# A change to a kernel

A Trainium2 kernel in Tile. Each change is traced through the code before it is run; then its result is given, and at the end why.

## The inputs

From the reference program:

~~~python
D_MODEL = 1024
BATCH = 1
SEQ = 512
DEPTH = 2
GRID_W = 64
CTX_LEN = 256
N_BRANCH = 4
BR_W = 384
S5_GROUP = 16
S5_GROUPS = BR_W // S5_GROUP
S5_STATE = 64
S5_DT_MIN = 1e-3
S5_DT_MAX = 1e-1
SGU_CHUNK = 128
SGU_HEADS = 6
SSD_HEADS = 6
SSD_HEAD_DIM = BR_W // SSD_HEADS
SSD_GROUPS = 2
SSD_STATE = 64
SSD_CHUNK = 128
SSD_CONV = 3
SSD_GN = SSD_GROUPS * SSD_STATE
SSD_CONV_CH = BR_W + 2 * SSD_GN
SSD_DT_MIN = 1e-3
SSD_DT_MAX = 1e-1
MLA_HEADS = 6
MLA_NOPE = 64
MLA_ROPE = 32
MLA_V = 64
MLA_QK = MLA_NOPE + MLA_ROPE
MLA_Q_LORA = 384
MLA_KV_LORA = 256
ATTN_BLOCK = 128
ROPE_BASE = 10000.0
ROPE_PAIRS_AXIS = MLA_ROPE // 4
FFN_HIDDEN = int(math.ceil(8 * D_MODEL / 3 / 256)) * 256
IN_SIZES = (BR_W, 2 * BR_W, BR_W + SSD_CONV_CH + 2 * SSD_HEADS, MLA_Q_LORA + MLA_KV_LORA + MLA_ROPE, N_BRANCH * D_MODEL)
IN_W = sum(IN_SIZES)
kernel_name = 'hybrid_s5_sgu_ssd_mla_prefix_dit'
~~~

The reference program's inputs, by name, type and shape:

~~~text
x: float32 [1, 512, 1024]
c: float32 [1, 1024]
ctx: float32 [1, 256, 1024]
c_ctx: float32 [1024]
w_ada: float32 [2, 1024, 6144]
b_ada: float32 [2, 6144]
norm1_g: float32 [2, 1024]
norm2_g: float32 [2, 1024]
w_in: float32 [2, 1024, 6956]
s5_a_re: float32 [2, 2, 24, 64]
s5_a_im: float32 [2, 2, 24, 64]
s5_b_re: float32 [2, 2, 24, 64, 16]
s5_b_im: float32 [2, 2, 24, 64, 16]
s5_c_re: float32 [2, 2, 24, 16, 64]
s5_c_im: float32 [2, 2, 24, 16, 64]
s5_log_dt: float32 [2, 2, 24]
s5_d: float32 [2, 384]
s5_w_glu: float32 [2, 384, 384]
sgu_ln_g: float32 [2, 384]
sgu_ln_b: float32 [2, 384]
sgu_w_s: float32 [2, 6, 128, 128]
sgu_b_s: float32 [2, 6, 128]
ssd_conv_w: float32 [2, 3, 640]
ssd_conv_b: float32 [2, 640]
ssd_a_log: float32 [2, 2, 6]
ssd_dt_bias: float32 [2, 2, 6]
ssd_d: float32 [2, 6]
ssd_norm_g: float32 [2, 384]
mla_q_a_norm: float32 [2, 384]
mla_w_uq: float32 [2, 384, 576]
mla_kv_a_norm: float32 [2, 256]
mla_w_ukv: float32 [2, 256, 768]
mla_q_norm: float32 [2, 96]
mla_k_norm: float32 [2, 96]
w_branch: float32 [2, 4, 384, 1024]
w_out: float32 [2, 1024, 1024]
w_ffn_in: float32 [2, 1024, 5632]
w_ffn_out: float32 [2, 2816, 1024]
~~~

## The kernel

This version passes the check below. Parts that the changes do not touch are left out, as marked.

~~~python
from contextlib import ExitStack
import numpy as np
import concourse.bass as bass
import concourse.tile as tile
from concourse import mybir
from concourse._compat import with_exitstack
F32 = mybir.dt.float32
F32R = mybir.dt.float32r
I32 = mybir.dt.int32
AF = mybir.ActivationFunctionType
ALU = mybir.AluOpType
AX = mybir.AxisListType
PSUM = bass.MemoryType.PSUM
DRAM = bass.MemoryType.DRAM
P = 128
D = 1024
KD = D // P
SEQ = 512
CTX = 256
TOK = CTX + SEQ
DEPTH = 2
BR = 384
NB = TOK // P
LAT = (CTX, SEQ, 0)
CTXS = (0, CTX, 1)
GELU_C = 0.7978845608028654
GELU_A = 0.044715
HID = 2816
C_S5 = 0
C_SGU_U = 384
C_SGU_V = 768
C_Z = 1152
C_XBC = 1536
C_DT = 2176
C_CQ = 2188
C_CKV = 2572
C_KR = 2828
C_GATE = 2860
K_ID, K_TU, K_TL, K_SL, K_SU, K_COS, K_SIN, K_ID16 = 0, 128, 256, 384, 512, 640, 704, 768
K_N = 784
# ... lines 41 to 56 left out
class Net:
    def __init__(s, ctx, tc, t, out):
        s.tc, s.nc, s.t, s.out = tc, tc.nc, t, out
        pool = lambda name, bufs, space=None: ctx.enter_context(
            tc.tile_pool(name=name, bufs=bufs, **({"space": space} if space else {})))
        s.cp = pool("const", 1)
        s.lp = pool("lay", 1)
        s.lp2 = pool("lay2", 2)
        s.wp = pool("w", 3)
        s.rp = pool("raw", 2)
        s.hp = pool("h", 16)
        s.gp = pool("g", 23)
        s.sp = pool("stage", 4)
        s.scp = pool("sc", 6)
        s.typ = pool("ty", 24)
        s.pacc = pool("pacc", 3, PSUM)
        s.pb1 = pool("pb1", 3, PSUM)
        s.pb2 = pool("pb2", 1, PSUM)
        s.dr = pool("dr", 1, DRAM)
        s.dma = s.nc.sync
        s.n = 0
    def nm(s, base):
        s.n += 1
        return f"{base}{s.n}"
    def tap(s, name, ap):
        pass
    def g(s, shape=None, dt=F32):
        return s.gp.tile(shape or [P, TOK], dt, tag="g", name=s.nm("g"))
    def h(s):
        return s.hp.tile([P, TOK], F32R, tag="h", name=s.nm("h"))
    def sc(s, shape=None):
        return s.scp.tile(shape or [P, 512], F32, tag="sc", name=s.nm("sc"))
    def st(s, shape=None):
        return s.sp.tile(shape or [P, TOK], F32, tag="st", name=s.nm("st"))
    def ty(s, shape):
        return s.typ.tile(shape, F32, tag="ty", name=s.nm("ty"))
    def acc(s):
        return s.pacc.tile([P, 512], F32, tag="acc", name=s.nm("acc"))
    def b1(s, shape=None):
        return s.pb1.tile(shape or [P, 512], F32, tag="b1", name=s.nm("b1"))
    def b2(s, shape=None):
        return s.pb2.tile(shape or [P, 1024], F32, tag="b2", name=s.nm("b2"))
    def dram(s, name, shape):
        return s.dr.tile(shape, F32, tag=name, name=name)
    def keep(s, name, shape, dt=F32, pool=None):
        return (pool or s.lp).tile(shape, dt, tag=name, name=s.nm(name))
    def act(s, out, x, f=AF.Copy, scale=1.0, bias=0.0, accum=None):
        kw = {} if accum is None else {"accum_out": accum}
        if f == AF.Copy and isinstance(scale, float) and scale == 1.0:
            s.nc.scalar.copy(out=out, in_=x)
        else:
            s.nc.scalar.activation(out=out, in_=x, func=f, scale=scale, bias=bias, **kw)
    def tt(s, out, a, b, op, e=None):
        (e or s.nc.vector).tensor_tensor(out=out, in0=a, in1=b, op=op)
    def mul(s, out, a, b, e=None):
        s.tt(out, a, b, ALU.mult, e)
    def add(s, out, a, b, e=None):
        s.tt(out, a, b, ALU.add, e)
    def sub(s, out, a, b, e=None):
        s.tt(out, a, b, ALU.subtract, e)
    def stt(s, out, a, sc, b, op0, op1):
        s.nc.vector.scalar_tensor_tensor(out=out, in0=a, scalar=sc, in1=b, op0=op0, op1=op1)
    def ts(s, out, a, s1, s2=None, op0=ALU.mult, op1=None, e=None):
        kw = {"op1": op1} if op1 is not None else {}
        (e or s.nc.vector).tensor_scalar(out=out, in0=a, scalar1=s1, scalar2=s2, op0=op0, **kw)
    def mm(s, out, l, r, start=True, stop=True):
        s.nc.tensor.matmul(out=out, lhsT=l, rhs=r, start=start, stop=stop)
    def tr(s, out, x):
        k = x.shape[0]
        s.nc.tensor.transpose(out, x, s.ident[:k, :k])
    def split(s, hi, lo, x, e=None):
        s.act(hi, x)
        s.sub(lo, x, hi.bitcast(F32), e or s.nc.gpsimd)
    def rsqrt(s, y, x):
        shape = list(x.shape)
        hx, t = s.ty(shape), s.ty(shape)
        s.ts(y.bitcast(I32), x.bitcast(I32), -0.5, float(0x5F3759DF), ALU.mult, ALU.add)
        s.ts(hx, x, -0.5)
        for _ in range(3):
            s.mul(t, y, y)
            s.mul(t, t, hx)
            s.stt(y, t, 1.5, y, ALU.add, ALU.mult)
    def exp(s, y, x):
        shape = list(x.shape)
        k, r, z, f = (s.ty(shape) for _ in range(4))
        s.ts(k, x, 1.4426950408889634, 12582912.0, ALU.mult, ALU.add)
        s.ts(k, k, 12582912.0, None, ALU.subtract)
        s.stt(r, k, -0.693359375, x, ALU.mult, ALU.add)
        s.stt(r, k, 2.12194440e-4, r, ALU.mult, ALU.add)
        s.ts(f, x, -87.3, None, ALU.is_ge)
        s.ts(k, k, -126.0, 127.0, ALU.max, ALU.min)
        s.ts(k, k, 127.0, 8388608.0, ALU.add, ALU.mult)
        s.ts(z.bitcast(I32), k, 1.0, None, ALU.mult)
        s.mul(f, f, z)
        s.ts(y, r, 1.9875691500e-4)
        for c in (1.3981999507e-3, 8.3334519073e-3, 4.1665795894e-2, 1.6666665459e-1, 5.0000001201e-1):
            s.stt(y, y, c, r, ALU.add, ALU.mult)
        s.stt(y, y, 1.0, r, ALU.add, ALU.mult)
        s.stt(y, y, 1.0, f, ALU.add, ALU.mult)
# ... lines 156 to 180 left out
        for o, a, b, lo, hi in ((sn, p, q, -0.5, 1.5), (cs, q, p, -1.5, 0.5)):
# ... lines 182 to 189 left out
    def tok_rsqrt(s, sq, nb, mul, eps):
        ps = s.b1()
        for b in range(nb):
            s.mm(ps[:, b * P:(b + 1) * P], sq[:, b * P:(b + 1) * P], s.ones)
        x, r = s.ty([P, nb]), s.ty([P, nb])
        s.ts(x, ps[:, 0:nb * P:P], mul, eps, ALU.mult, ALU.add)
        s.rsqrt(r, x)
        return r
    def bcast_tok(s, r, nb):
        dg = s.sc()
        for b in range(nb):
            s.ts(dg[:, b * P:(b + 1) * P], s.ident, r[:, b:b + 1])
        ps = s.b1()
        s.mm(ps[:, :nb * P], s.ones, dg[:, :nb * P])
        return ps
    def setup(s):
        t = s.t
        k = s.cp.tile([P, K_N], F32, tag="k", name="k")
        s.dma.dma_start(out=k, in_=t["consts"])
        s.k = k
        s.ident = k[:, K_ID:K_ID + P]
        s.ones = s.cp.tile([P, P], F32, tag="ones", name="ones")
        s.nc.vector.memset(s.ones, 1.0)
    def params(s, l):
        t, q = s.t, {}
        rows = s.sc([P, P])
        at, names = 0, {}
        for name, n, ap in (
            ("b_ada", 48, t["b_ada"][l]), ("n1", 8, t["norm1_g"][l]), ("n2", 8, t["norm2_g"][l]),
            ("cw", 15, t["ssd_conv_w"][l]), ("cb", 5, t["ssd_conv_b"][l]), ("ng", 3, t["ssd_norm_g"][l]),
            ("qa", 3, t["mla_q_a_norm"][l]), ("kva", 2, t["mla_kv_a_norm"][l]),
        ):
            if len(ap.shape) == 2:
                ap = ap.rearrange("a (n f) -> (a n) f", f=P)
            else:
                ap = ap.rearrange("(n f) -> n f", f=P)
            s.dma.dma_start(out=rows[at:at + n, :], in_=ap)
            names[name] = (at, n)
            at += n
        ps = s.b1()
        s.tr(ps[:, :at], rows[:at, :])
        prm = s.keep("prm", [P, at], pool=s.lp2)
        s.act(prm, ps[:, :at])
        for name, (a, n) in names.items():
            q[name] = prm[:, a:a + n]
        hc = s.keep("hc", [P, 20], pool=s.lp2)
        s.ts(hc, prm[:, names["cw"][0]:names["cw"][0] + 20], 0.5)
        q["cw"], q["cb"] = hc[:, 0:15], hc[:, 15:20]
        def bc(name, ap, n):
            v = s.keep(name, [P, n])
            s.dma.dma_start(out=v, in_=ap.partition_broadcast(P))
            return v
        q["lng"], q["lnb"] = bc("lng", t["sgu_ln_g"][l], BR), bc("lnb", t["sgu_ln_b"][l], BR)
        q["alog"] = bc("alog", t["ssd_a_log"][l].rearrange("a b -> (a b)"), 12)
        q["dtb"] = bc("dtb", t["ssd_dt_bias"][l].rearrange("a b -> (a b)"), 12)
        q["qn"], q["kn"] = bc("qn", t["mla_q_norm"][l], 96), bc("kn", t["mla_k_norm"][l], 96)
        bs = s.keep("bs", [P, 3, P])
        dd = s.keep("dd", [P, 3])
        for j in range(2):
            rows_ = slice(64 * j, 64 * j + 64)
            s.dma.dma_start(out=bs[rows_], in_=t["sgu_b_s"][l].rearrange("(c j) t -> j c t", j=2)[j].partition_broadcast(64))
            s.dma.dma_start(out=dd[rows_], in_=t["ssd_d"][l].rearrange("(c j) -> j c", j=2)[j].partition_broadcast(64),)
        q["bs"], q["dd"] = bs, dd
        return q
    def cond(s):
        t = s.t
        rows = s.sc([16, P])
        s.dma.dma_start(out=rows[0:8, :], in_=t["c"].rearrange("o (n f) -> (o n) f", f=P))
        s.dma.dma_start(out=rows[8:16, :], in_=t["c_ctx"].rearrange("(n f) -> n f", f=P))
        ps = s.b1()
# ... lines 260 to 263 left out
        cT = s.cp.tile([P, KD, 32], F32, tag="cT", name="cT")
# ... lines 265 to 268 left out
    def ada_start(s, l, q):
        return {"l": l, "q": q, "m": s.keep("mod", [P, 48, 2], pool=s.lp2), "f": {}}
    def ada_chunk(s, a, i):
        raw = s.rp.tile([P, KD, 256], F32, tag="raw", name=s.nm("raw"))
        s.dma.dma_start(out=raw, in_=s.t["w_ada"][a["l"]][:, 256 * i:256 * i + 256].rearrange("(k p) f -> p k f", p=P))
        ps = s.b1()
        for k in range(KD):
            j = 32 * (k % 4)
            s.mm(ps[j:j + 32, :256], s.cT[:, k, :], raw[:, k, :], start=k < 4, stop=k >= 4)
        part = s.sc([P, 256])
        s.act(part, ps[:, :256])
        p2 = s.b1([P, 2, 4, 32])
        for b in range(2):
            s.tr(p2[:, b], part[:, b * P:(b + 1) * P])
        m = a["m"]
        s.nc.vector.tensor_reduce(out=m[:, 2 * i:2 * i + 2, :], in_=p2[:, :, :, 0:2].rearrange("p b j v -> p b v j"),
                                  axis=AX.X, op=ALU.add)
        s.add(m[:, 2 * i:2 * i + 2, :], m[:, 2 * i:2 * i + 2, :],
              a["q"]["b_ada"][:, 2 * i:2 * i + 2].unsqueeze(2).to_broadcast([P, 2, 2]))
        if i % 4 == 3:
            s.ada_part(a, i // 4)
# ... lines 290 to 304 left out
    def load_x(s):
        xs = [s.g() for _ in range(KD)]
        at = 0
        for src, n in ((s.t["ctx"], 2), (s.t["x"], 4)):
            for i in range(0, n, 2):
                raw = s.rp.tile([P, 2, D], F32, tag="raw", name=s.nm("raw"))
# ... lines 311 to 318 left out
    def vcopy(s, out, x):
        s.nc.vector.tensor_copy(out=out, in_=x)
    def spill(s, d, x):
        s.dma.dma_start(out=d, in_=x)
    def norm_mod(s, xs, gs, sh, segs):
        hh, hl = [s.h() for _ in range(KD)], [s.h() for _ in range(KD)]
        for off, n, v in segs:
            sl = slice(off, off + n)
            a = s.sc()
            for k in range(KD):
                if k == 0:
                    s.act(a[:, :n], xs[k][:, sl], AF.Square)
                else:
                    q = s.sc()
                    s.act(q[:, :n], xs[k][:, sl], AF.Square)
                    s.add(a[:, :n], a[:, :n], q[:, :n])
            rb = s.bcast_tok(s.tok_rsqrt(a, n // P, 1.0 / D, 1e-6), n // P)
            for k in range(KD):
                x, u = s.sc(), s.sc()
                s.mul(x[:, :n], xs[k][:, sl], rb[:, :n])
                g, b = gs[:, k, v:v + 1], sh[:, k, v:v + 1]
                s.act(hh[k][:, sl], x[:, :n], AF.Identity, scale=g, bias=b)
                s.ts(u[:, :n], x[:, :n], g, b, ALU.mult, ALU.add)
                s.sub(hl[k][:, sl], u[:, :n], hh[k][:, sl].bitcast(F32), s.nc.gpsimd)
        return hh, hl
    def weights(s, ap, c0, width, kt=KD, step=P):
        for c in range(c0, c0 + width, 2 * step):
            w = min(2 * step, c0 + width - c)
            raw = s.rp.tile([P, kt, w], F32, tag="raw", name=s.nm("raw"))
            s.dma.dma_start(out=raw, in_=ap[:, c:c + w].rearrange("(k p) f -> p k f", p=P))
            for o in range(0, w, step):
                yield s.wsplit(raw[:, :, o:o + min(step, w - o)])
    def wsplit(s, raw):
        sh = list(raw.shape)
        hi = s.wp.tile(sh, F32R, tag="whi", name=s.nm("whi"))
        lo = s.wp.tile(sh, F32R, tag="wlo", name=s.nm("wlo"))
        s.split(hi, lo, raw)
        return hi, lo, sh[2]
    def mm3(s, out, terms):
        n = len(terms)
        for i, (lh, ll, rh, rl) in enumerate(terms):
            s.mm(out, lh, rl, start=i == 0, stop=False)
            s.mm(out, lh, rh, start=False, stop=False)
            s.mm(out, ll, rh, start=False, stop=i == n - 1)
    def proj(s, w, rh, rl, segs, cb):
        hi, lo, m = w
        for off, n, v in segs:
            ps = s.acc()
            sl = slice(off, off + n)
            s.mm3(ps[:m, :n], [(hi[:, k, :], lo[:, k, :], rh[k][:, sl], rl[k][:, sl]) for k in range(hi.shape[1])])
            cb(ps[:m, :n], off, n, v)
    def gelu2(s, out, x):
        n = x.shape[-1]
        m = x.shape[0]
        q = s.sc()[:m, :n]
        s.act(q, x, AF.Square)
        s.stt(q, q, 1.0 / GELU_A, x, ALU.add, ALU.mult)
        s.act(q, q, AF.Tanh, scale=GELU_C * GELU_A)
        s.stt(out, q, 1.0, x, ALU.add, ALU.mult)
    def sgu_prep(s, l):
        raw = s.g([P, 6, P])
        s.dma.dma_start(out=raw, in_=s.t["sgu_w_s"][l].rearrange("h t s -> t h s"))
        wsT = s.keep("wsT", [P, 6, P])
        ps = s.b2([P, 8, P])
        for h in range(6):
            s.tr(ps[:, h, :], raw[:, h, :])
        s.act(wsT, ps[:, 0:6, :])
        return wsT
    def sgu(s, q, wsT, u, v, segs, yd):
        tbs = [b for off, n, _ in segs for b in range(off // P, (off + n) // P)]
        nb = len(tbs)
# ... lines 390 to 411 left out
        for c in range(3):
            y = s.st()
            for off, n, _ in segs:
# ... lines 415 to 424 left out
                s.spill(yd[c][:, off:off + n], y[:, off:off + n])
    def mla(s, l, q, xd, kd, segs, yd):
        t = s.t
        allsegs = [LAT, CTXS]
        eps = 1e-6
        for part, nk in (("q", 3), ("kv", 2)):
            w_ap = t["mla_w_uq"][l] if part == "q" else t["mla_w_ukv"][l]
            nw = 576 if part == "q" else 768
            g_a = q["qa"] if part == "q" else q["kva"]
            wh, wl = [], []
            for k in range(nk):
                raw = s.st([P, nw])
                s.dma.dma_start(out=raw, in_=w_ap[k * P:(k + 1) * P, :])
                hi, lo = s.g([P, nw], F32R), s.g([P, nw], F32R)
                s.act(hi, raw, AF.Copy, scale=g_a[:, k:k + 1])
                s.stt(lo, raw, g_a[:, k:k + 1], hi.bitcast(F32), ALU.mult, ALU.subtract)
                wh.append(hi)
                wl.append(lo)
            psegs = segs if part == "q" else allsegs
            xh, xl = [], []
            sq = {off: s.sc() for off, n, _ in psegs}
            for k in range(nk):
                x = s.st()
                hi, lo = s.g(None, F32R), s.g(None, F32R)
                for off, n, _ in psegs:
                    sl = slice(off, off + n)
                    s.dma.dma_start(out=x[:, sl], in_=xd[(0 if part == "q" else 3) + k][:, sl])
                    s.split(hi[:, sl], lo[:, sl], x[:, sl])
                    if k == 0:
                        s.act(sq[off][:, :n], x[:, sl], AF.Square)
                    else:
                        z = s.sc()
                        s.act(z[:, :n], x[:, sl], AF.Square)
                        s.add(sq[off][:, :n], sq[off][:, :n], z[:, :n])
                xh.append(hi)
                xl.append(lo)
            for off, n, v in psegs:
                r = s.tok_rsqrt(sq[off], n // P, 1.0 / (nk * P), eps)
                for b0 in range(0, n // P, 2):
                    s.mla_pair(part, q, kd, off, off // P + b0, b0, r[:, b0:b0 + 2], nk, nw, xh, xl, wh, wl)
# ... lines 465 to 470 left out
        tiles = []
# ... lines 472 to 521 left out
    def mla_alloc(s, segs):
        s.mla_q = {b: s.g([P, 6, P]) for off, n, _ in segs for b in range(off // P, (off + n) // P)}
        s.mla_k = {b: s.g([P, 6, P]) for b in range(NB)}
        vp = [s.g([P, 2, 6, 64]) for _ in range(NB // 2)]
        s.mla_v = {b: vp[b // 2][:, b % 2] for b in range(NB)}
    def attend(s, segs, yd):
        scale = 96.0 ** -0.5
        for c in range(3):
            for off, n, _ in segs:
                keys = list(range(NB)) if off == CTX else list(range(CTX // P))
                nk, nq = len(keys), n // P
                o = s.b1()
                for h2 in range(2):
                    h = 2 * c + h2
                    pr = []
                    for b in range(nq):
                        tb = off // P + b
                        ps = s.b2([P, 8, P])
                        for j, kb in enumerate(keys):
                            s.mm(ps[:, j, :], s.mla_q[tb][:96, h, :], s.mla_k[kb][:96, h, :])
                        nm, su, ri = s.ty([P, 1]), s.ty([P, 1]), s.ty([P, 1])
                        s.nc.vector.tensor_reduce(out=nm, in_=ps[:, 0:nk, :], axis=AX.XY, op=ALU.max)
                        s.ts(nm, nm, -scale)
                        p = s.g([P, 6, P])
                        s.act(p[:, 0:nk, :], ps[:, 0:nk, :], AF.Exp, scale=scale, bias=nm, accum=su)
                        s.nc.vector.reciprocal(out=ri, in_=su)
                        s.ts(p[:, 0:nk, :], p[:, 0:nk, :], ri)
                        pr.append(p)
                    for j, kb in enumerate(keys):
                        ps = s.b1()
                        for b in range(nq):
                            s.tr(ps[:, b * P:(b + 1) * P], pr[b][:, j, :])
                        pt = s.sc()
                        (s.act if j % 2 else s.vcopy)(pt[:, :n], ps[:, :n])
                        s.mm(o[64 * h2:64 * h2 + 64, :n], s.mla_v[kb][:, h, :], pt[:, :n], start=j == 0, stop=j == nk - 1)
                y = s.st()
                s.act(y[:, :n], o[:, :n])
                s.spill(yd[c][:, off:off + n], y[:, :n])
    def ssd(s, l, q, zd, xd, kd, segs, yd):
        allsegs = [LAT, CTXS]
        gp = s.nc.gpsimd
        full = len(segs) == 2
# ... lines 564 to 566 left out
        dt, dA, ex = s.keep("ssdt", [P, NB, 12]), s.keep("ssda", [P, NB, 12]), s.keep("ssex", [P, 3, NB, 12])
# ... lines 568 to 573 left out
        ps = s.b1([P, 3, NB * 12])
# ... lines 575 to 639 left out
        for b in act:
# ... lines 641 to 652 left out
            for d in range(2):
# ... lines 654 to 675 left out
                s.mul(e, e, gm[:, d].unsqueeze(2).to_broadcast([P, 2, 3, P]))
                pd.append(e.rearrange("p g h l -> p (g h) l"))
            py = s.b1()
            for c in range(3):
                o = py[:, c * P:(c + 1) * P]
                if yoff is not None:
                    s.mm(o, yoff[:, 2 * c:2 * c + 2, :].rearrange("p h e -> p (h e)"), s.ident, stop=False)
                for d in range(2):
# ... lines 684 to 689 left out
        for off, n, _ in segs:
            sl = slice(off, off + n)
            a = s.sc()
            for c in range(3):
# ... lines 694 to 703 left out
            for c in range(3):
                y = s.st()
                s.stt(y[:, :n], yT[c][:, sl], q["ng"][:, c:c + 1], rb[:, :n], ALU.mult, ALU.mult)
                s.spill(yd[c][:, sl], y[:, :n])
    def softplus(s, y, x):
        shape = list(x.shape)
        a, e, z, w = (s.ty(shape) for _ in range(4))
        s.ts(a, x, -1.0)
        s.tt(a, a, x, ALU.min)
        s.exp(e, a)
        s.ts(z, e, 2.0, None, ALU.add)
# ... lines 715 to 717 left out
        s.ts(y, w, 2.0 / 17)
        for k in (15, 13, 11, 9, 7, 5, 3):
            s.stt(y, y, 2.0 / k, w, ALU.add, ALU.mult)
        s.stt(y, y, 2.0, z, ALU.add, ALU.mult)
        s.ts(a, x, 0.0, None, ALU.max)
        s.add(y, y, a)
    def s5_prep(s, l):
        t, nc, gp = s.t, s.nc, s.nc.gpsimd
        q = {}
        U = 24
        rows = s.sc([U, 3, P])
        for j, name in enumerate(("s5_a_re", "s5_a_im")):
            s.dma.dma_start(out=rows[:, j, :], in_=t[name][l].rearrange("d (t g) n -> (d t) (g n)", g=2))
        ld = s.ty([U, 2])
        s.dma.dma_start(out=ld, in_=t["s5_log_dt"][l].rearrange("d (t g) -> (d t) g", g=2))
        s.vcopy(rows[:, 2, :].rearrange("p (g n) -> p g n", g=2), ld.unsqueeze(2).to_broadcast([U, 2, 64]))
        ps = s.b1([P, 3, U])
        for j in range(3):
            s.tr(ps[:, j, :], rows[:, j, :])
        are, aim, x = s.ty([P, U]), s.ty([P, U]), s.ty([P, U])
        s.vcopy(are, ps[:, 0])
        s.vcopy(aim, ps[:, 1])
        s.vcopy(x, ps[:, 2])
        bc = {}
        cc, bb, bs, pw = s.g([P, 2, U, 16]), s.g([P, 2, U, 16]), s.g([P, 2, U, 16]), s.g([P, 3, U, 9])
        for name in ("s5_b_re", "s5_b_im", "s5_c_re", "s5_c_im"):
            raw = s.rp.tile([U, 2048], F32, tag="raw", name=s.nm("raw"))
            isb = name[3] == "b"
            if isb:
                s.dma.dma_start(out=raw, in_=t[name][l].rearrange("d (t g) n c -> (d t) (g n c)", g=2))
            else:
                for g in range(2):
                    s.dma.dma_start(out=raw.rearrange("r (c g n) -> r g c n", g=2, n=64)[:, g],
                                    in_=t[name][l].rearrange("d (t g) c n -> (d t) g c n", g=2)[:, g])
            ps = s.b1([P, 16, U])
            for c in range(16):
                s.tr(ps[:, c, :], raw[:, c::16] if isb else raw[:, c * P:(c + 1) * P])
            v = cc[:, int(name.endswith("im"))] if not isb else s.sc([P, U, 16])
            s.act(v.rearrange("p u c -> p c u"), ps)
            bc[name] = v
        q["cre"], q["cim"] = bc["s5_c_re"], bc["s5_c_im"]
        dt, mag, r8 = s.ty([P, U]), s.ty([P, U]), s.keep("r8", [P, U])
        s.exp(dt, x)
        s.mul(x, are, dt)
        s.exp(mag, x)
        s.mul(x, aim, dt)
        sn, cs = s.ty([P, U]), s.ty([P, U])
# ... lines 765 to 768 left out
        q["r8"] = r8
        pr, pi, pin = (pw[:, j] for j in range(3))
        gp.memset(pr[:, :, 0:1], 1.0)
        gp.memset(pi[:, :, 0:1], 0.0)
# ... lines 773 to 790 left out
        for n in (1, 2, 4):
            o = slice(n + 1, 2 * n + 1)
            b = lambda v: v[:, :, n:n + 1].to_broadcast([P, U, n])
            x1, x2 = s.sc([P, U, n]), s.sc([P, U, n])
            s.mul(x1, pr[:, :, 1:n + 1], b(pr))
# ... lines 796 to 801 left out
        q["pr"], q["pi"], q["pin"] = pr, pi, pin
        uc, us = s.keep("uc", [P, U]), s.keep("us", [P, U])
        c_, s_ = cs, sn
        for _ in range(3):
# ... lines 806 to 814 left out
        s.mul(uc, uc, t1)
        s.mul(us, us, t1)
        q["uc"], q["us"] = uc, us
        bbr, bbi = bb[:, 0], bb[:, 1]
        frb, fib = fr.unsqueeze(2).to_broadcast([P, U, 16]), fi.unsqueeze(2).to_broadcast([P, U, 16])
        x1, x2 = s.sc([P, U, 16]), s.sc([P, U, 16])
        br, bi = bc["s5_b_re"], bc["s5_b_im"]
        s.mul(x1, br, frb)
        s.mul(x2, bi, fib)
        s.sub(bbr, x1, x2)
        s.mul(x1, bi, frb)
        s.mul(x2, br, fib)
        s.add(bbi, x1, x2)
        q["bbr"], q["bbi"] = bbr, bbi
        q["bbs"] = []
        for e in range(2):
            v = bs[:, e]
            s.vcopy(v[0:64], bbr[64 * e:64 * e + 64])
            s.vcopy(v[64:P], bbi[64 * e:64 * e + 64])
            q["bbs"].append(v)
        dr = s.ty([U, 16])
        s.dma.dma_start(out=dr, in_=t["s5_d"][l].rearrange("(g c) -> g c", c=16))
        ps = s.b1([P, U])
        s.tr(ps[:16, :], dr)
        dm = s.g([16, U, 16])
        s.mul(dm, s.k[:16, K_ID16:K_ID16 + 16].unsqueeze(1).to_broadcast([16, U, 16]), ps[:16].unsqueeze(2).to_broadcast([16, U, 16]))
        q["dm"] = dm
        return q
    def s5_tables(s, q, t0):
        gp = s.nc.gpsimd
        C = 96
        tc_, ts_, co = s.g([P, 6, C]), s.g([P, 6, C]), s.g([P, 6, C])
        w = s.ty([P, 2, 6])
        for j, v in enumerate((q["uc"], q["us"])):
            gp.tensor_copy(out=w[:, j].rearrange("p (d t) -> p d t", d=2), in_=v.rearrange("p (d t) -> p d t", d=2)[:, :, t0:t0 + 3])
        gp.tensor_copy(out=tc_[:, :, 1], in_=w[:, 0])
        gp.tensor_copy(out=ts_[:, :, 1], in_=w[:, 1])
# ... lines 852 to 854 left out
        while n < C:
            m = min(n, C - n)
            w2, x = s.ty([P, 2, 6]), s.ty([P, 3, 6])
            s.mul(x[:, 0:2], w, w, gp)
# ... lines 859 to 861 left out
            w = w2
            wb = lambda j: w[:, j].unsqueeze(2).to_broadcast([P, 6, m])
            a, b = s.sc([P, 2, 6, m]), s.sc([P, 2, 6, m])
            s.mul(a[:, 0], tc_[:, :, 0:m], wb(0), gp)
# ... lines 866 to 876 left out
        gp, V = s.nc.gpsimd, s.nc.vector
# ... lines 878 to 921 left out
    def s5_quarter(s, q, i4, ud, yd, segs):
        gp = s.nc.gpsimd
        t0 = 3 * i4
        C = 96
# ... lines 926 to 928 left out
        s.dma.dma_start(out=x, in_=ud[i4])
        ps = s.b2([P, 2, 512])
# ... lines 931 to 935 left out
        ps = s.b2([P, 2, 512])
# ... lines 937 to 979 left out
        ps = s.b2([P, 8, P])
# ... lines 981 to 988 left out
        ps = s.b2([P, 2, 512])
        for k in range(8):
            s.tr(ps[:96, k // 4, (k % 4) * C:(k % 4) * C + C], ys[:, k].rearrange("p g c -> p (g c)"))
        yt = s.g([96, TOK])
        s.act(yt.rearrange("p (j a b) -> p a b j", a=2, b=4), ps[:96, :, :BR].rearrange("p a (b j) -> p a b j", b=4))
        z = s.st([96, TOK])
        for off, n, _ in segs:
            s.gelu2(z[:, off:off + n], yt[:, off:off + n])
            s.spill(yd[96 * i4:96 * i4 + 96, off:off + n], z[:, off:off + n])
    def s5_glu(s, l, yd2, segs, yd):
        ws = []
        for k in range(3):
            raw = s.st([P, BR])
            s.dma.dma_start(out=raw, in_=s.t["s5_w_glu"][l][k * P:(k + 1) * P, :])
            w = s.g([P, 2, BR], F32R)
            s.split(w[:, 0], w[:, 1], raw)
            ws.append(w)
        ys, yh, yl = [], [], []
        for k in range(3):
            y, hi, lo = s.g(), s.g(None, F32R), s.g(None, F32R)
            for off, n, _ in segs:
                sl = slice(off, off + n)
                s.dma.dma_start(out=y[:, sl], in_=yd2[k * P:(k + 1) * P, sl])
                s.split(hi[:, sl], lo[:, sl], y[:, sl])
            ys.append(y)
            yh.append(hi)
            yl.append(lo)
        for c in range(3):
            o = s.st()
            for off, n, _ in segs:
                sl = slice(off, off + n)
                ps = s.b1()
                s.mm3(ps[:, :n], [(ws[k][:, 0, c * P:(c + 1) * P], ws[k][:, 1, c * P:(c + 1) * P], yh[k][:, sl], yl[k][:, sl]) for k in range(3)])
                z = s.sc()
                s.act(z[:, :n], ps[:, :n], AF.Tanh, scale=0.25)
                s.stt(o[:, sl], z[:, :n], 1.0, ys[c][:, sl], ALU.add, ALU.mult)
                s.spill(yd[c][:, sl], o[:, sl])
    def mix(s, l, q, f, wsT, hh, hl, segs, full):
        t = s.t
        w_in = t["w_in"][l]
        alls = [LAT, CTXS]
        dr = lambda name, shape: s.dram(f"{name}{l}", shape)
        dxb = [dr(f"xbc{c}_", [P, TOK]) for c in range(5)]
        dz = [dr(f"z{c}_", [P, TOK]) for c in range(3)]
        dq = [dr(f"mq{c}_", [P, TOK]) for c in range(5)]
        ds5 = [dr(f"s5u{c}_", [96, TOK]) for c in range(4)]
        dy5 = dr("s5y", [BR, TOK])
        yd = [[dr(f"y{i}_{c}_", [P, TOK]) for c in range(3)] for i in range(4)]
        gd = [dr(f"gate{i}_", [P, TOK]) for i in range(32)]
        def to_dram(d, m=P, f=None):
            y = s.st()
            def cb(ps, off, n, v):
                o = y[:m, off:off + n]
                (f or s.act)(o, ps)
                s.spill(d[:m, off:off + n], o)
            return cb
        def gelu_cb(y):
            return lambda ps, off, n, v: s.gelu2(y[:, off:off + n], ps)
        def run(c0, width, segs_, cbs, step=P):
            for w, cb in zip(s.weights(w_in, c0, width, step=step), cbs):
                s.proj(w, hh, hl, segs_, cb())
        u, v = [s.g() for _ in range(3)], [s.g() for _ in range(3)]
        run(C_SGU_U, 2 * BR, segs, [lambda y=y: gelu_cb(y) for y in u + v])
        run(C_CQ, BR, segs, [lambda c=c: to_dram(dq[c]) for c in range(3)])
        run(C_CKV, 256, alls, [lambda c=c: to_dram(dq[3 + c]) for c in range(2)])
        raw = s.rp.tile([P, KD, 44], F32, tag="raw", name=s.nm("raw"))
        for c0, a, n in ((C_DT, 0, 12), (C_KR, 12, 32)):
            s.dma.dma_start(out=raw[:, :, a:a + n], in_=w_in[:, c0:c0 + n].rearrange("(k p) f -> p k f", p=P))
        kd = s.keep("kd", [P, NB, 44])
        kf = s.st([44, TOK])
        s.proj(s.wsplit(raw), hh, hl, alls, lambda ps, off, n, v: s.act(kf[:, off:off + n], ps))
        ps = s.b1([P, NB, 44])
        for b in range(NB):
            s.tr(ps[:, b, :], kf[:, b * P:(b + 1) * P])
        s.vcopy(kd, ps)
        s.sgu(q, wsT, u, v, segs, yd[1])
        def silu2(o, ps):
            z = s.sc()[:, :ps.shape[-1]]
            s.act(z, ps, AF.Tanh, scale=0.5)
            s.stt(o, z, 1.0, ps, ALU.add, ALU.mult)
        run(C_XBC, 512, alls, [lambda c=c: to_dram(dxb[c]) for c in range(4)])
        run(C_XBC + 512, P, segs, [lambda: to_dram(dxb[4])])
        run(C_Z, BR, segs, [lambda c=c: to_dram(dz[c], f=silu2) for c in range(3)])
        run(C_S5, BR, alls, [lambda c=c: to_dram(ds5[c], 96) for c in range(4)], step=96)
        s.mla_alloc(segs)
        s.mla(l, q, dq, kd, segs, yd[3])
        s.attend(segs, yd[3])
        s.ssd(l, q, dz, dxb, kd, segs, yd[2])
        s5 = s.s5_prep(l)
        for i in range(4):
            s.s5_quarter(s5, i, ds5, dy5, segs)
        s.s5_glu(l, dy5, segs, yd[0])
        run(C_GATE, 4 * D, segs, [lambda i=i: to_dram(gd[i], f=lambda o, ps: s.act(o, ps, AF.Tanh, scale=0.5)) for i in range(32)])
        return yd, gd
    def merge(s, l, yd, gd, segs):
        m = [s.g() for _ in range(KD)]
        mh, ml = [s.h() for _ in range(KD)], [s.h() for _ in range(KD)]
        fac = (0.25, 0.5, 1.0, 1.0)
        order = (1, 3, 2, 0)
        for j, i in enumerate(order):
            yh, yl = [], []
            for k in range(3):
                y, hi, lo = s.st(), s.g(None, F32R), s.g(None, F32R)
                for off, n, _ in segs:
                    sl = slice(off, off + n)
                    s.dma.dma_start(out=y[:, sl], in_=yd[i][k][:, sl])
                    s.act(hi[:, sl], y[:, sl], AF.Copy, scale=fac[i])
                    if fac[i] == 1.0:
                        s.sub(lo[:, sl], y[:, sl], hi[:, sl].bitcast(F32))
                    else:
                        s.stt(lo[:, sl], y[:, sl], fac[i], hi[:, sl].bitcast(F32), ALU.mult, ALU.subtract)
                yh.append(hi)
                yl.append(lo)
            for o, w in enumerate(s.weights(s.t["w_branch"][l, i], 0, D, kt=3)):
                gt = s.st()
                def cb(ps, off, n, v, o=o, gt=gt):
                    sl = slice(off, off + n)
                    s.dma.dma_start(out=gt[:, sl], in_=gd[8 * i + o][:, sl])
                    if j == 0:
                        s.stt(m[o][:, sl], gt[:, sl], 1.0, ps, ALU.add, ALU.mult)
                        return
                    x = s.sc()[:, :n]
                    s.stt(x, gt[:, sl], 1.0, ps, ALU.add, ALU.mult)
                    s.add(m[o][:, sl], m[o][:, sl], x, s.nc.gpsimd)
                    if j == 3:
                        s.split(mh[o][:, sl], ml[o][:, sl], m[o][:, sl], s.nc.vector)
                s.proj(w, yh, yl, segs, cb)
        return mh, ml
    def layer(s, l, q, f, wsT, xs, xd, extra):
        full = l < DEPTH - 1
        segs = [LAT, CTXS] if full else [LAT]
        hh, hl = s.norm_mod(xs, f["gs1"], f["sh1"], [LAT, CTXS])
        for k in range(KD):
            s.spill(xd[k], xs[k])
        yd, gd = s.mix(l, q, f, wsT, hh, hl, segs, full)
        mh, ml = s.merge(l, yd, gd, segs)
        xn = [s.g() for _ in range(KD)]
        def out_cb(o):
            def cb(ps, off, n, v):
                sl = slice(off, off + n)
                x = s.sc()[:, :n]
                s.dma.dma_start(out=x, in_=xd[o][:, sl])
                s.stt(xn[o][:, sl], ps, f["g1"][:, o, v:v + 1], x, ALU.mult, ALU.add)
            return cb
        for sg in segs:
            for o, w in enumerate(s.weights(s.t["w_out"][l], 0, D)):
                s.proj(w, mh, ml, [sg], out_cb(o))
        hh, hl = s.norm_mod(xn, f["gs2"], f["sh2"], segs)
        wi, wo = s.t["w_ffn_in"][l], s.t["w_ffn_out"][l]
        chunks = [(0, 6), (6, 6), (12, 5), (17, 5)]
        for ci, (c0, nc_) in enumerate(chunks):
            ah, al = [], []
            for i in range(0, nc_, 2):
                w = min(2, nc_ - i)
                c = (c0 + i) * P
                wg = list(s.weights(wi, c, w * P))
                wu = list(s.weights(wi, HID + c, w * P))
                for j in range(w):
                    hi, lo = s.g(None, F32R), s.g(None, F32R)
                    for sg in segs:
                        off, n, v = sg
                        sl = slice(off, off + n)
                        pg = []
                        s.proj(wg[j], hh, hl, [sg], lambda ps, *a: pg.append(ps))
                        z = s.sc()[:, :n]
                        s.act(z, pg[0], AF.Tanh, scale=0.5)
                        s.stt(z, z, 1.0, pg[0], ALU.add, ALU.mult)
                        s.proj(wu[j], hh, hl, [sg], lambda ps, *a: pg.append(ps))
                        y = s.sc()[:, :n]
                        s.mul(y, z, pg[1])
                        s.split(hi[:, sl], lo[:, sl], y)
                    ah.append(hi)
                    al.append(lo)
                next(extra, None)
            last = ci == len(chunks) - 1
            def acc_cb(o):
                def cb(ps, off, n, v):
                    sl = slice(off, off + n)
                    s.stt(xn[o][:, sl], ps, f["g2"][:, o, v:v + 1], xn[o][:, sl], ALU.mult, ALU.add)
                    if last and not full:
                        s.finish(o, xn[o])
                return cb
            for sg in ([[x] for x in segs] if last else [segs]):
                for o, w in enumerate(s.weights(wo[c0 * P:(c0 + nc_) * P], 0, D, kt=nc_)):
                    s.proj(w, ah, al, sg, acc_cb(o))
        return xn
    def finish(s, o, x):
        ps = s.b1()
        for b in range(4):
            s.tr(ps[:, b * P:(b + 1) * P], x[:, CTX + b * P:CTX + (b + 1) * P])
        y = s.sc()
        s.act(y, ps)
        s.dma.dma_start(out=s.out[0].rearrange("(b p) f -> p b f", p=P)[:, :, o * P:(o + 1) * P],
                        in_=y.rearrange("p (b f) -> p b f", f=P))
    def run(s):
        s.setup()
        s.cond()
        q = s.params(0)
        xs = s.load_x()
        a = s.ada_start(0, q)
        for i in range(24):
            s.ada_chunk(a, i)
        xd = [s.dram(f"x0_{k}", [P, TOK]) for k in range(KD)]
        st = {"q": q, "a": a, "w": s.sgu_prep(0)}
        nxt = {}
        def prepare():
            nxt["q"] = s.params(1)
            nxt["a"] = s.ada_start(1, nxt["q"])
            for i in range(24):
                s.ada_chunk(nxt["a"], i)
                if i % 2:
                    yield
            nxt["w"] = s.sgu_prep(1)
            yield
        ex = prepare()
        xs = s.layer(0, q, a["f"], st["w"], xs, xd, ex)
        for _ in ex:
            pass
        xd = [s.dram(f"x1_{k}", [P, TOK]) for k in range(KD)]
        s.layer(1, nxt["q"], nxt["a"]["f"], nxt["w"], xs, xd, iter(()))
@with_exitstack
def kernel_body(ctx: ExitStack, tc: tile.TileContext, *aps):
    Net(ctx, tc, dict(zip(_INS, aps)), aps[len(_INS)]).run()
_DATA = ["x", "c", "ctx", "c_ctx", "w_ada", "b_ada", "norm1_g", "norm2_g", "w_in",
         "s5_a_re", "s5_a_im", "s5_b_re", "s5_b_im", "s5_c_re", "s5_c_im", "s5_log_dt", "s5_d", "s5_w_glu",
         "sgu_ln_g", "sgu_ln_b", "sgu_w_s", "sgu_b_s",
         "ssd_conv_w", "ssd_conv_b", "ssd_a_log", "ssd_dt_bias", "ssd_d", "ssd_norm_g",
         "mla_q_a_norm", "mla_w_uq", "mla_kv_a_norm", "mla_w_ukv", "mla_q_norm", "mla_k_norm",
         "w_branch", "w_out", "w_ffn_in", "w_ffn_out"]
_INS = _DATA + ["consts"]
_OUT = (1, SEQ, D)
def kernel(**inputs):
# ... lines 1221 to 1224 left out
    for name in _INS:
        a = np.ascontiguousarray(inputs[name] if name != "consts" else constants())
        arrays[f"in_{name}_dram"] = a
        args.append(nc.dram_tensor(f"in_{name}_dram", a.shape, mybir.dt.from_np(a.dtype), kind="ExternalInput").ap())
    args.append(nc.dram_tensor("out_0_dram", _OUT, F32, kind="ExternalOutput").ap())
    with tile.TileContext(nc) as tc:
        kernel_body(tc, *args)
    r = run_bass_kernel_spmd(nc, [arrays], core_ids=[0])
    return r.results[0]["out_0_dram"]
~~~

## The check

Each version is built for the chip and then run in the instruction-level simulator with its race detector on. The run must end, and the outputs must be finite and agree with the reference within bounds. A version can fail by a data race, a semaphore race, a deadlock, NaN or inf, wrong values, a read of memory that it has not written, or a refusal by the build. The simulator fills memory that was never written with NaN and refuses most reads of bytes that still belong to an earlier tile. Tile gives a tile its slot at its first write; tiles of one tag take their slots in the order in which the code first writes them, while other ready work may be reordered; a deadlock over slots is found when the kernel is built.

## Change 1, to the kernel above

~~~diff
--- before.py
+++ after.py
@@ -62,13 +62,14 @@
         s.cp = pool("const", 1)
         s.lp = pool("lay", 1)
         s.lp2 = pool("lay2", 2)
-        s.wp = pool("w", 3)
+        s.wp = pool("w", 2)
         s.rp = pool("raw", 2)
         s.hp = pool("h", 16)
-        s.gp = pool("g", 23)
-        s.sp = pool("stage", 4)
+        s.gp = pool("g", 22)
+        s.sp = pool("stage", 2)
+        s.gsp = pool("gstage", 3)
         s.scp = pool("sc", 6)
-        s.typ = pool("ty", 24)
+        s.typ = pool("ty", 20)
         s.pacc = pool("pacc", 3, PSUM)
         s.pb1 = pool("pb1", 3, PSUM)
         s.pb2 = pool("pb2", 1, PSUM)
@@ -88,6 +89,8 @@
         return s.scp.tile(shape or [P, 512], F32, tag="sc", name=s.nm("sc"))
     def st(s, shape=None):
         return s.sp.tile(shape or [P, TOK], F32, tag="st", name=s.nm("st"))
+    def gs(s):
+        return s.gsp.tile([P, TOK], F32, tag="gs", name=s.nm("gs"))
     def ty(s, shape):
         return s.typ.tile(shape, F32, tag="ty", name=s.nm("ty"))
     def acc(s):
@@ -721,7 +724,24 @@
         s.stt(y, y, 2.0, z, ALU.add, ALU.mult)
         s.ts(a, x, 0.0, None, ALU.max)
         s.add(y, y, a)
-    def s5_prep(s, l):
+    def s5_load(s, l):
+        U = 24
+        v = s.keep("s5bc", [P, 4, U, 16])
+        for j, name in enumerate(("s5_b_re", "s5_b_im", "s5_c_re", "s5_c_im")):
+            raw = s.rp.tile([U, 2048], F32, tag="raw", name=s.nm("raw"))
+            ap = s.t[name][l]
+            if j < 2:
+                s.dma.dma_start(out=raw, in_=ap.rearrange("d (t g) n c -> (d t) (g n c)", g=2))
+            else:
+                for g in range(2):
+                    s.dma.dma_start(out=raw.rearrange("r (c g n) -> r g c n", g=2, n=64)[:, g],
+                                    in_=ap.rearrange("d (t g) c n -> (d t) g c n", g=2)[:, g])
+            ps = s.b1([P, 16, U])
+            for c in range(16):
+                s.tr(ps[:, c, :], raw[:, c::16] if j < 2 else raw[:, c * P:(c + 1) * P])
+            s.act(v[:, j].rearrange("p u c -> p c u"), ps)
+        return v
+    def s5_prep(s, l, cc):
         t, nc, gp = s.t, s.nc, s.nc.gpsimd
         q = {}
         U = 24
@@ -738,24 +758,8 @@
         s.vcopy(are, ps[:, 0])
         s.vcopy(aim, ps[:, 1])
         s.vcopy(x, ps[:, 2])
-        bc = {}
-        cc, bb, bs, pw = s.g([P, 2, U, 16]), s.g([P, 2, U, 16]), s.g([P, 2, U, 16]), s.g([P, 3, U, 9])
-        for name in ("s5_b_re", "s5_b_im", "s5_c_re", "s5_c_im"):
-            raw = s.rp.tile([U, 2048], F32, tag="raw", name=s.nm("raw"))
-            isb = name[3] == "b"
-            if isb:
-                s.dma.dma_start(out=raw, in_=t[name][l].rearrange("d (t g) n c -> (d t) (g n c)", g=2))
-            else:
-                for g in range(2):
-                    s.dma.dma_start(out=raw.rearrange("r (c g n) -> r g c n", g=2, n=64)[:, g],
-                                    in_=t[name][l].rearrange("d (t g) c n -> (d t) g c n", g=2)[:, g])
-            ps = s.b1([P, 16, U])
-            for c in range(16):
-                s.tr(ps[:, c, :], raw[:, c::16] if isb else raw[:, c * P:(c + 1) * P])
-            v = cc[:, int(name.endswith("im"))] if not isb else s.sc([P, U, 16])
-            s.act(v.rearrange("p u c -> p c u"), ps)
-            bc[name] = v
-        q["cre"], q["cim"] = bc["s5_c_re"], bc["s5_c_im"]
+        bb, bs, pw = s.g([P, 2, U, 16]), s.g([P, 2, U, 16]), s.g([P, 3, U, 9])
+        q["cre"], q["cim"] = cc[:, 2], cc[:, 3]
         dt, mag, r8 = s.ty([P, U]), s.ty([P, U]), s.keep("r8", [P, U])
         s.exp(dt, x)
         s.mul(x, are, dt)
@@ -818,7 +822,7 @@
         bbr, bbi = bb[:, 0], bb[:, 1]
         frb, fib = fr.unsqueeze(2).to_broadcast([P, U, 16]), fi.unsqueeze(2).to_broadcast([P, U, 16])
         x1, x2 = s.sc([P, U, 16]), s.sc([P, U, 16])
-        br, bi = bc["s5_b_re"], bc["s5_b_im"]
+        br, bi = cc[:, 0], cc[:, 1]
         s.mul(x1, br, frb)
         s.mul(x2, bi, fib)
         s.sub(bbr, x1, x2)
@@ -1023,7 +1027,7 @@
                 s.act(z[:, :n], ps[:, :n], AF.Tanh, scale=0.25)
                 s.stt(o[:, sl], z[:, :n], 1.0, ys[c][:, sl], ALU.add, ALU.mult)
                 s.spill(yd[c][:, sl], o[:, sl])
-    def mix(s, l, q, f, wsT, hh, hl, segs, full):
+    def mix(s, l, q, f, wsT, bc, hh, hl, segs, full):
         t = s.t
         w_in = t["w_in"][l]
         alls = [LAT, CTXS]
@@ -1036,7 +1040,7 @@
         yd = [[dr(f"y{i}_{c}_", [P, TOK]) for c in range(3)] for i in range(4)]
         gd = [dr(f"gate{i}_", [P, TOK]) for i in range(32)]
         def to_dram(d, m=P, f=None):
-            y = s.st()
+            y = s.gs()
             def cb(ps, off, n, v):
                 o = y[:m, off:off + n]
                 (f or s.act)(o, ps)
@@ -1074,7 +1078,7 @@
         s.mla(l, q, dq, kd, segs, yd[3])
         s.attend(segs, yd[3])
         s.ssd(l, q, dz, dxb, kd, segs, yd[2])
-        s5 = s.s5_prep(l)
+        s5 = s.s5_prep(l, bc)
         for i in range(4):
             s.s5_quarter(s5, i, ds5, dy5, segs)
         s.s5_glu(l, dy5, segs, yd[0])
@@ -1100,7 +1104,7 @@
                 yh.append(hi)
                 yl.append(lo)
             for o, w in enumerate(s.weights(s.t["w_branch"][l, i], 0, D, kt=3)):
-                gt = s.st()
+                gt = s.gs()
                 def cb(ps, off, n, v, o=o, gt=gt):
                     sl = slice(off, off + n)
                     s.dma.dma_start(out=gt[:, sl], in_=gd[8 * i + o][:, sl])
@@ -1114,13 +1118,13 @@
                         s.split(mh[o][:, sl], ml[o][:, sl], m[o][:, sl], s.nc.vector)
                 s.proj(w, yh, yl, segs, cb)
         return mh, ml
-    def layer(s, l, q, f, wsT, xs, xd, extra):
+    def layer(s, l, q, f, wsT, bc, xs, xd, extra):
         full = l < DEPTH - 1
         segs = [LAT, CTXS] if full else [LAT]
         hh, hl = s.norm_mod(xs, f["gs1"], f["sh1"], [LAT, CTXS])
         for k in range(KD):
             s.spill(xd[k], xs[k])
-        yd, gd = s.mix(l, q, f, wsT, hh, hl, segs, full)
+        yd, gd = s.mix(l, q, f, wsT, bc, hh, hl, segs, full)
         mh, ml = s.merge(l, yd, gd, segs)
         xn = [s.g() for _ in range(KD)]
         def out_cb(o):
@@ -1189,7 +1193,7 @@
         for i in range(24):
             s.ada_chunk(a, i)
         xd = [s.dram(f"x0_{k}", [P, TOK]) for k in range(KD)]
-        st = {"q": q, "a": a, "w": s.sgu_prep(0)}
+        st = {"w": s.sgu_prep(0), "b": s.s5_load(0)}
         nxt = {}
         def prepare():
             nxt["q"] = s.params(1)
@@ -1198,14 +1202,14 @@
                 s.ada_chunk(nxt["a"], i)
                 if i % 2:
                     yield
-            nxt["w"] = s.sgu_prep(1)
+            nxt["w"], nxt["b"] = s.sgu_prep(1), s.s5_load(1)
             yield
         ex = prepare()
-        xs = s.layer(0, q, a["f"], st["w"], xs, xd, ex)
+        xs = s.layer(0, q, a["f"], st["w"], st["b"], xs, xd, ex)
         for _ in ex:
             pass
         xd = [s.dram(f"x1_{k}", [P, TOK]) for k in range(KD)]
-        s.layer(1, nxt["q"], nxt["a"]["f"], nxt["w"], xs, xd, iter(()))
+        s.layer(1, nxt["q"], nxt["a"]["f"], nxt["w"], nxt["b"], xs, xd, iter(()))
 @with_exitstack
 def kernel_body(ctx: ExitStack, tc: tile.TileContext, *aps):
     Net(ctx, tc, dict(zip(_INS, aps)), aps[len(_INS)]).run()
~~~

### Trace

**Step 1. Diff in order.**
- Pools: tags `whi` and `wlo` go from 3 to 2 slots each, `g` 23 to 22, `st` 4 to 2, `ty` 24 to 20. A new pool `gsp` holds tag `gs`, 3 slots of [128, 768] F32.
- `gs()` is a new helper.
- `s5_load(l)` is new: `s5bc` [128, 4, 24, 16] in `lay` (1 slot), four `raw` loads of [24, 2048], four `b1` tiles [128, 16, 24], and four copies into `v[:, j]`.
- `s5_prep` takes `cc`. Its own load loop, one `g` tile and two `sc` tiles are removed. `cre`, `cim`, `br`, `bi` become slices of `cc`.
- `to_dram` and merge's `gt` move from `st` to `gs`.
- `mix`, `layer` and `run` pass `bc`. `s5_load(0)` runs before layer 0, and `s5_load(1)` runs after `sgu_prep(1)` in `prepare`.

**Step 2. Space.** `whi` and `wlo` are at most [128, 8, 128] F32R, 4096 bytes a partition, so the pool loses 8192. `g` loses 3072 and `st` loses 6144. `gs` adds 9216 and `s5bc` adds 4·24·16·4 = 6144. The sum is -2048 before the `ty` saving. SBUF does not grow, and the PSUM pools are unchanged.

**Step 3. `s5bc` contents.** Are the four parts in the right places? The names are enumerated b_re, b_im, c_re, c_im as j = 0..3. Readers use `cc[:, 0], cc[:, 1]` for B and `cc[:, 2], cc[:, 3]` for C. The `j < 2` test replaces `isb` for both the load and the transpose source, so b uses `raw[:, c::16]` and c uses 128-column blocks as before. The `b1` tile is 16·24·4 = 1536 bytes, inside one 2 KiB bank. `s.act` copies PSUM to SBUF on ScalarE, which may read PSUM. Each part is written whole before `s5_prep` reads it.

**Step 4. One slot of `s5bc` for two layers.** Could layer 1's load overwrite layer 0's? Layer 0's last C readers are in its S5 quarters, inside `mix`. `next(extra, None)` comes only in the FFN, after `merge`. The second tile's first write therefore waits for readers that come earlier in the code and do not need it. The order is acyclic as far as the printed lines show.

**Step 5. `gs` with 3 slots.** `to_dram` makes one tile per weight chunk. It is written in the callbacks and spilled at once: chunk 0 writes 512 and then 256 columns, and chunk 3 reuses chunk 0's slot once its spills end. In merge, `gt` is filled by DMA and read by `s.stt` in the same callback. No `gs` tile waits on a later one.

**Step 6. `st` with 2 slots.** In `mla`, `raw` and `x` end inside one k trip. In merge, `y` ends in its k trip. `kf` is read by six transposes and ends. In `s5_glu`, `raw` ends before `o` starts. Uses inside `ssd`, `s5_quarter` and `mla_pair` are partly left out and are not judged.

**Step 7. `g` with 22 slots.** The FFN holds 8 `xn` plus 6·2 `ah`/`al`, which is 20, and 21 with `sgu_prep`'s `raw`. `attend` holds 6 + 6 + 3 plus four `p` of a head, 19 at least. In the kv part of `mla`, q 6, k 6, v 3, weights 4 and x 4 name 23 tiles. Whether the last k and v are written before the last matmul releases the weights and x lies in the left-out lines of `mla_pair`, so this stays open. `ty` at 20 likewise depends partly on left-out callers.

**Step 8. `whi` with 2 slots, ordinary users.** `run`, merge, `w_out` and `acc_cb` take `s.weights` lazily: split one pair, `proj` it, go on. Pair 2 reuses pair 0's slot after its `proj`. Two slots suffice there.

**Step 9. `whi` in the FFN.** Here the generator is drained first:
`wg = list(s.weights(wi, c, w * P))`
`wu = list(s.weights(wi, HID + c, w * P))`
With w = 2 each list has two pairs, so four `whi` tiles are first written in the order wg0, wg1, wu0, wu1. The older count was 3: wg0, wg1 and wu0 sat together, and wu1 waited until all of wg0's reads ended, which needs only wg0 and wu0. With 2 slots, wg0 and wg1 fill the tag. When can wu0 get one?

**Step 10. Layer 0, chunk 0, i = 0, j = 0.** `full = l < DEPTH - 1` is 0 < 1, so `segs = [LAT, CTXS]`. The loop over `sg` issues:
- a. `s.proj(wg[0], …)` on LAT, accumulator A1;
- b. `s.proj(wu[0], …)` on LAT, A2;
- c. `s.proj(wg[0], …)` on CTXS, A3;
- d. `s.proj(wu[0], …)` on CTXS, A4.

wu0 needs a slot from wg0 or wg1. wg0's last reader is c. wg1's readers come at j = 1, after d, with accumulators A5 onward. Thus wu0's first write waits at least for c.

**Step 11. Can c run ahead of b?** Each `proj` takes `ps = s.acc()`, all of one tag `acc` with 3 slots. Having a free third bank does not help: tiles of one tag are first written in code order, so A3 is first written only after A2. A2's first write is b's matmul `s.mm(out, lh, rl, …)`, which reads wu0's hi as `lh`. The cycle is: wu0 write → slot of wg0 → read c → A3 after A2 → b → wu0 write. Using wg1's slot instead needs A5, which is also behind A2. `wlo` has the same two slots, and wu0's lo, computed from its hi, waits behind this cycle.

**Step 12. Does any other FFN case escape?** In layer 1, `segs = [LAT]`, so wg0 is released after A1, wu0 enters, and the chain moves. That does not save layer 0, where all four chunks begin with w = 2. The first one already blocks.

**Step 13. Forecast.** The new S5 loads, the `gs` moves and the space hold on the printed lines, while the `g` and `ty` counts remain partly unseen. The certain fault is the FFN of layer 0: two slots for a four-tile working order that needs three, with the `acc` order closing the cycle on every schedule. The slot deadlock should be found when the kernel is built, before any value is computed.

Verdict before the run: it deadlocks (chance of passing: 4 in 100).

### Result

The version deadlocked.

~~~text
DeadlockException: Deadlock detected!
Tile whi2182_10832 (needed by I-10834, InstTensorCopy from kernel.py::109) is waiting for a slot of tag 'whi' of pool 'w' (bufs=2); all of that tag's slots are held by whi2177_10822, whi2179_10826.
Tile raw2223_11124 (needed by I-11125, InstDMACopy from kernel.py::276) is waiting for a slot of tag 'raw' of pool 'raw' (bufs=2); all of that tag's slots are held by raw2181_10830, raw2219_11106.
If the tiles on a line above must be live at the same time, raise bufs= for their tag or give some of them another tag.
  line 1234, in kernel: with tile.TileContext(nc) as tc:
~~~

## Trying a fix

Steps 9 to 11 found this fault. The waiting `whi2182_10832` is wu0; `whi2177_10822` and `whi2179_10826` are wg0 and wg1. The `raw` line is a consequence: `raw2181_10830` waits for its split, blocking `raw2223_11124`. The repair must interleave gate and up pairs; only these two `list` calls drain `weights`.

~~~diff
--- before.py
+++ after.py
@@ -1146,7 +1146,5 @@
                 w = min(2, nc_ - i)
                 c = (c0 + i) * P
-                wg = list(s.weights(wi, c, w * P))
-                wu = list(s.weights(wi, HID + c, w * P))
-                for j in range(w):
+                for wg, wu in zip(s.weights(wi, c, w * P), s.weights(wi, HID + c, w * P)):
                     hi, lo = s.g(None, F32R), s.g(None, F32R)
                     for sg in segs:
@@ -1154,9 +1152,9 @@
                         sl = slice(off, off + n)
                         pg = []
-                        s.proj(wg[j], hh, hl, [sg], lambda ps, *a: pg.append(ps))
+                        s.proj(wg, hh, hl, [sg], lambda ps, *a: pg.append(ps))
                         z = s.sc()[:, :n]
                         s.act(z, pg[0], AF.Tanh, scale=0.5)
                         s.stt(z, z, 1.0, pg[0], ALU.add, ALU.mult)
-                        s.proj(wu[j], hh, hl, [sg], lambda ps, *a: pg.append(ps))
+                        s.proj(wu, hh, hl, [sg], lambda ps, *a: pg.append(ps))
                         y = s.sc()[:, :n]
                         s.mul(y, z, pg[1])
~~~

The `whi` and `wlo` order becomes wg0, wu0, wg1, wu1. The first two fill both slots and serve both segments; each later pair waits only for earlier projections. Two `raw` tiles now live across the j trips, exactly its two slots, and no third is requested until both second splits are issued in code. Pool space and arithmetic stay unchanged. The remaining risk is layer 1 or a left-out user of the reduced `g`, `st` or `ty` counts. Chance of passing: 88 in 100.

The patched version passed the check.

The run confirms that the interleaved order clears both waits with two slots; the patched version was not run on a chip. It cures the fault. "The repair must interleave" is too strong for the order: by step 9 a third slot would break the cycle too, though taking back that line of the change needs its 8192 bytes again, which do not fit beside the rest of change 1. Given up is overlap: each `raw` slot stays held until its own second pair is split, and the next load waits for one of them. No other printed place needs mending.

## Why change 1 failed

Each new `whi` tile needs an old one whose last reader does not depend on it. Draining both generators breaks this in layer 0, because tiles of one tag are first written in code order, which the check's text states and which `acc` obeys too. Before the change, `pool("w", 3)` protected these lines: wu0 took the third slot.

On a chip. The build stops while the instructions are being ordered, so no program exists and nothing reaches a chip.

The trace in hindsight. The forecast was right. Steps 9 to 11 decided it, and the message's holders agree.

Step 7 is false in "21 with `sgu_prep`'s `raw`": `prepare` yields thirteen times, and the FFN calls `next(extra, None)` 3+3+3+3 = 12 times, so `sgu_prep(1)` runs in `for _ in ex:` after layer 0. The FFN count is 20. Step 4 reaches a sound order but overlooks that `s5_load(1)` runs in that same drain.

Steps 6 and 7 left `st`, `g` and `ty` open over left-out lines; the patched version keeps those slot counts and passed, which settles them. Step 12's claim that layer 1 moves was not run with two slots and the drained lists.

To carry over. When a change lowers a pool's slots, check each place that drains a tile generator with `list(...)` before its consumers, and follow each slot's last reader through the write order of every other tag it needs.
